# A change to a kernel

A Trainium2 kernel in raw Bass. Each change is traced through the code before it is run; then its result is given, and at the end why.

## The inputs

From the reference program:

~~~python
D_MODEL = 1024
BATCH = 1
SEQ = 1024
DEPTH = 1
D_MIX = D_MODEL
SSM_WIDTH = D_MIX // 2
SSM_GROUP = 16
SSM_GROUPS = SSM_WIDTH // SSM_GROUP
SSM_STATE = 64
MLA_HEADS = 4
QK_NOPE = 128
QK_ROPE = 64
QK_DIM = QK_NOPE + QK_ROPE
V_HEAD = 128
MLA_WIDTH = MLA_HEADS * V_HEAD
Q_LORA = 256
KV_LORA = 128
PLE_DIM = 256
ROPE_THETA = 10000.0
Q_BLOCK = 128
LN_EPS = 1e-5
RMS_EPS = 1e-6
DT_MIN = 1e-3
DT_MAX = 1e-1
MAX_POS_OFFSET = 4096
DEEPNORM_ALPHA = (2 * DEPTH) ** 0.25
DEEPNORM_BETA = (8 * DEPTH) ** -0.25
IN_SPLITS = (SSM_WIDTH, SSM_WIDTH, Q_LORA, KV_LORA, QK_ROPE, MLA_WIDTH)
D_IN = sum(IN_SPLITS)
IN_SPLIT_POINTS = tuple(int(v) for v in np.cumsum(IN_SPLITS)[:-1])
GRID_W = 64
HEAD_DIM = 64
N_HEADS_DIL = 8
N_HEADS_NA = 8
WIDTH_DIL = N_HEADS_DIL * HEAD_DIM
WIDTH_NA = N_HEADS_NA * HEAD_DIM
DIL_PATTERNS = ((128, 1), (512, 4), (2048, 16))
QUERY_BLOCK = 64
NA_ROWS_MAX = 8
NA_COLS = 16
T5_BUCKETS = 32
T5_MAX_DISTANCE = 1024
D_FF = 2816
CONV_WIDTH = 3
def setup_inputs(seed=0):
    out = dict(first_inputs(seed))
    for name, value in second_inputs(seed + 1).items():
        if name != "x":
            out[name + "_2"] = value
    return out
def setup_inputs(seed=0):
    import zlib
    import numpy as np
    out = dict(_drawn_inputs(seed))
    spreads = {}
    factors = {'a_re': 64.0,
     'a_im': 64.0,
     'log_dt': 64.0,
     'b_re': 64.0,
     'b_im': 64.0,
     'c_re': 64.0,
     'c_im': 64.0,
     'b_glu': 8.0,
     'q_norm_g': 8.0,
     'kv_norm_g': 8.0,
     'g_mix_2': 8.0,
     'g_ffn_2': 3.758,
     'conv_b_2': 8.0,
     'g_final_2': 2.704}
    for name, (base, spread) in spreads.items():
        noise = np.random.default_rng([zlib.crc32(name.encode()), seed]).standard_normal(out[name].shape)
        drawn = base * np.exp(spread * noise) if base else spread * noise
        out[name] = __import__('jax').numpy.asarray(drawn.astype(out[name].dtype))
    for name, factor in factors.items():
        out[name] = (out[name] * factor).astype(out[name].dtype)
    return out
~~~

## The kernel

This version passes the check below. Parts that the changes do not touch are left out, as marked.

~~~python
import math
from contextlib import ExitStack
import numpy as np
import concourse.bass as bass
from concourse import mybir
F32 = mybir.dt.float32
I32 = mybir.dt.int32
F32R = mybir.dt.float32r
ALU = mybir.AluOpType
ACT = mybir.ActivationFunctionType
P = 128
SEQ = 1024
D = 1024
FT = D // P
BANK = 512
PAGE = 1024
RING = 4
PAGES, FRONT = 50, 12
# ... lines 19 to 22 left out
PAIRS = GROUPS // 2
STEP = P // GC
# ... lines 25 to 28 left out
N_UP = 22
# ... lines 30 to 43 left out
def program(nc, t, out):
    with ExitStack() as ctx:
        sems = {}
        def S(name):
            if name not in sems:
                sems[name] = ctx.enter_context(nc.semaphore(name))
            return sems[name]
        front = ctx.enter_context(nc.sbuf_tensor("front", [P, FRONT * PAGE], F32))
        back = ctx.enter_context(nc.sbuf_tensor("back", [P, (PAGES - FRONT) * PAGE], F32))
        pages_at = nc.sbuf_base - PAGES * PAGE * 4
        def cols(a, b, parts=P):
            if b <= FRONT * PAGE:
                return front[0:parts, a:b]
            return back[0:parts, a - FRONT * PAGE:b - FRONT * PAGE]
        def rounded_pages(name, a, n):
            return [nc.alloc_sbuf_tensor_at(f"{name}_{k}", [P, PAGE], F32R, offset=pages_at + at * PAGE * 4)[:, :]
                    for k, at in enumerate(range(a, a + n) if isinstance(a, int) else a)]
        ps = ctx.enter_context(nc.psum_tensor("ps", [P, 8, BANK], F32))
        def sb(name, cols, dt=F32):
            return ctx.enter_context(nc.sbuf_tensor(f"sb_{name}", [P, cols], dt))
        def page(a, n=1, off=0):
            return cols(a * PAGE + off, (a + n) * PAGE + off)
        def pages(a, n):
            return page(a, n).rearrange("p (k t) -> p k t", k=n)
        def two(b):
            return ps[:, b:b + 2, :].rearrange("p a b -> p (a b)")
# ... lines 70 to 75 left out
        ada = sb("ada", 48)
# ... lines 77 to 139 left out
        VTR = pages(16, 4)
        MRG, GT = pages(20, FT), pages(38, 2)
        U2_G, P1_G, U3_G, S2_G = (cols(40 * PAGE + BANK * k, 40 * PAGE + BANK * (k + 1)) for k in range(4))
        ACTV, UPB, UPC = pages(20, 6), pages(38, 2), pages(18, 2)
        ACT_BACK = [42, 43, 44, 45, 46, 47, 48, 49, 28, 29, 30, 31, 26, 27, 18, 19]
# ... lines 145 to 151 stand in the diff
                 .rearrange("p (k t) -> p k t", k=FT) for n, a in (("h_high", 4), ("h_low", 42))]
        HH, HL = ([x[:, k, :] for k in range(FT)] for x in H_ALL)
        WR = rounded_pages("w_parts", 34, 4)
        WR_LAST = rounded_pages("w_parts_last", 42, 2)
        WR_1 = rounded_pages("w_parts_1", 36, 4)
        MH, ML = rounded_pages("mix_high", (15, 46, 48, 49, 42, 43, 44, 45), 8), \
            rounded_pages("mix_low", (16, 17, 18, 19, 24, 25, 26, 27), 8)
        UH, UL = rounded_pages("u_high", (12, 13, 14, 20, 21, 22, 23, 40), 8), \
            rounded_pages("u_low", (16, 17, 18, 19, 24, 25, 26, 27), 8)
        GATE_FIRST = rounded_pages("gate_first", 20, 2)
        AR = rounded_pages("ffn_parts", (32, 33, 40, 41, 12, 13, 14, 15), 8)
        WR_UP = rounded_pages("up_parts", (16, 17, 34, 36, 35, 37), 6)
        def rounded(name, a, n):
# ... lines 165 to 170 stand in the diff
        TG_HIGH = [of_half(rounded(f"tg_high{i}", a, 2)) for i, a in enumerate((26, 22, 12))] + \
# ... lines 172 to 177 stand in the diff
        T_LOW = [of_half(rounded(f"t_low{i}", a, 2)) for i, a in enumerate((30, 40, 14))] + \
            [quarter(rounded("t_low3", 42, 4).rearrange("p (k t) -> p k t", k=4), 0, 1)]
        BH = rounded_pages("branch_high", (12, 13, 14, 15, 32, 33, 40, 41), 8)
        BL = rounded_pages("branch_low", (28, 29, 30, 31, 16, 17, 18, 19), 8)
        WR_GATES = rounded_pages("gate_parts", (34, 36, 35, 37, 32, 33), 6)
        gate_spill = nc.dram_tensor("gates", (16, P, SEQ), F32, kind="Internal").ap()
        act_spill = nc.dram_tensor("activations", (16, P, SEQ), F32, kind="Internal").ap()
        x_spill = nc.dram_tensor("residual", (D, SEQ), F32, kind="Internal").ap()\
# ... lines 186 to 259 left out
        def attention_dve(dve, A, bufs, items, per_turn, turns, scale, before):
            SBUF, PTB = bufs
            n, step, used = len(items), 0, 0
            for what in steps_of(items, per_turn, turns):
# ... lines 264 to 266 left out
                if isinstance(what, str):
                    _, dst, times = turns[int(what)]
# ... lines 269 to 356 left out
        def dl_pe(pe):
            for u in range(DL_UNITS + DL_OUT):
                if u < DL_UNITS:
                    hp, b = divmod(u, 8)
                    first = dl_window(b)[0]
# ... lines 362 to 607 left out
        def spread_tiles(pe, x, bank=4):
# ... lines 609 to 612 left out
        def norm_pe(pe, N, kts, src, ones_, centered, T, ready=None, parts=FT):
# ... lines 614 to 626 left out
        ADDED = {"rms_ffn": 7, "final": 4}
# ... lines 628 to 630 left out
            return tiles_to("rms_ffn", 0) + SUMMED.index(N) + k - ADDED[N] + 1
        def square_act(act, N, k, src, T):
            if k - 2 >= ADDED[N]:
                act.wait_ge(S("norm_square_used"), summed_to(N, k - 2))
            elif k >= 2:
                act.wait_ge(S("tile_added"), added_to(N, k - 2))
            act.activation(T[k % 2], src(k), ACT.Square).then_inc(S("norm_square"), 1)
        def square_dve(dve, N, k, T):
            if k == 0:
                return
            dve.wait_ge(S("norm_square"), squares_to(N, k + 1))
            if k >= 2:
                dve.wait_ge(S("tile_added"), added_to(N, k - 1))
            dve.tensor_tensor(T[2], T[0] if k == 1 else T[2], T[k % 2], ALU.add).then_inc(S("tile_added"), 1)
# ... lines 645 to 660 left out
            return tiles_to("rms_ffn", 0) + 2 + h
# ... lines 662 to 730 left out
        def rstd_dve(dve, N, kts, src, centered, T, between=None):
# ... lines 732 to 804 left out
        B_V2 = B_QK1 + 16
        B_QK2 = B_V2 + 4
        B_MERGE = B_QK2 + 16
        B_WOUT2 = B_MERGE + 24
# ... lines 809 to 833 stand in the diff
        up_dve = [("t", 1), ("t", 2), ("t", 4), ("t", 3), ("left_v", 0), ("right_v", 0), ("left_g", 0), ("right_g", 0),
                  ("s1", 2), ("left_v", 1), ("right_v", 1), ("s4", 2), ("left_g", 1), ("right_g", 1), ("c11", 2),
                  ("s1", 3), ("c22", 2)]
        up_act = [("v", 0), ("g", 0), ("gelu", 0), ("v", 1), ("p1", 2), ("g", 1), ("u2", 2), ("gelu", 1), ("u3", 2)]
        for n_ in range(FIRST + 1, N_GATES + 1):
            gates_dve += [("s4", n_)] * (n_ < N_GATES) + [("c12", n_ - 1)]
            gates_act += [("c21", n_ - 1), ("g", n_ - 1)] + [("p1", n_)] * (n_ < N_GATES) + [("v", n_ - 1)]
            if n_ < N_GATES:
                gates_dve += [("c11", n_)] + [("s1", n_ + 1)] * (n_ + 1 < N_GATES) + [("c22", n_)]
                gates_act += [("u2", n_), ("u3", n_)]
        for n_ in range(FIRST + 1, N_UP + 1):
            up_dve += [("s4", n_)] * (n_ < N_UP) + [("left_g", n_ - 1), ("right_g", n_ - 1), ("c12", n_ - 1)] + \
                [("left_v", n_ - 1), ("right_v", n_ - 1)]
            up_act += [("c21", n_ - 1), ("g", n_ - 1)] + [("p1", n_)] * (n_ < N_UP) + [("gelu", n_ - 1), ("v", n_ - 1)]
# ... lines 848 to 871 stand in the diff
            at = kk % N_UP
            return ACTV[:, (16 + at) % 6, :] if at < 6 else page(ACT_BACK[at - 6])
        @block.sync
        def _(sp):
            def load(b, q, src, cols=PAGE):
                sp.dma_start(ring[:, b % RING, 0:cols], src).then_inc(S(f"w_landed{b % RING}"), 16)
            def loads(base, first, srcs):
                for j, (src, cols) in enumerate(srcs):
                    if not (isinstance(first, int) and first + j < RING):
                        sp.wait_ge(S("w_used"), first + (j - RING + 1))
                    load(base + j, None, src, cols)
            def tile_of(w, m):
                return (w[bass.ds(m, 1)].rearrange("a p n -> (a p) n"), w.shape[2])
# ... lines 885 to 895 left out
            loads(B_GLU, B_GLU, [tile_of(t["w_glu"], m) for m in range(2)])
            loads(B_PP, B_PP, [tile_of(t["w_pp"], m) for m in range(2)])
            def slot_free(b):
                o = b - RING
# ... lines 900 to 906 stand in the diff
            def stage(b0, per, its, srcs):
                for j, (src, cols) in enumerate(srcs(0)):
                    name, count = slot_free(b0 + j)
                    sp.wait_ge(S(name), count)
                    load(b0 + j, None, src, cols)
                if its > 1:
                    kinds = KINDS[b0 - B_WOUT:b0 - B_WOUT + per]
                    more = {"w_split": kinds.count("split"), "raw_used": kinds.count("raw")}
                    with sp.Fori(1, its) as i:
                        for j, (src, cols) in enumerate(srcs(i)):
                            name, count = slot_free(b0 + per + j)
                            sp.wait_ge(S(name), i * more[name] + (count - more[name]))
                            load(b0 + j, None, src, cols)
# ... lines 920 to 944 left out
            for hp in range(4):
                if hp >= 2:
                    sp.wait_ge(S("na_scores_read"), 16 * (hp - 1))
                for i in range(2):
                    for r in range(16):
                        first = min(max(r - 4, 0), 8)
# ... lines 951 to 976 left out
            sp.wait_ge(S("tile_done"), GATES.done(N_GATES - 1, 5))
# ... lines 978 to 982 left out
            first_gates(1)
            for m in range(4, 8):
                branch_block(m)
# ... lines 986 to 992 stand in the diff
                if 4 <= n < 20:
                    sp.wait_ge(S("ffn_ready"), n - 3)
                    sp.wait_ge(S("spilled"), 32 + 16 * (n - 4))
# ... lines 996 to 1011 left out
        def _(pool):
# ... lines 1013 to 1059 left out
            for k in range(4):
# ... lines 1061 to 1063 left out
                pool.tensor_tensor(ML[k], GS[:, k, :], MH[k].bitcast(F32), ALU.subtract).then_inc(S("gs_split"), 1)
            pool.wait_ge(S("mla_out"), 32)
            pool.dma_start(PT_IN, t["pT"].rearrange("(k p) t -> p k t", p=P)).then_inc(S("p_landed"), 16)
            def split(b, i=0, per=0):
                n, more = nth(b), KINDS[b - B_WOUT:b - B_WOUT + per].count("split")
                pool.wait_ge(S(f"w_landed{b % RING}"), i * (16 * per // RING) + 16 * (b // RING + 1))
# ... lines 1070 to 1075 stand in the diff
                    pool.wait_ge(S("tile_done"), UP.all_done() - 4 + 2 * (b - B_DOWN))
                elif b == B_DOWN + N_UP - 1:
                    pool.wait_ge(S("ffn_split"), N_UP + 8)
                elif b >= B_DOWN + 2:
                    pool.wait_ge(S("down_used"), 2 * (b - B_DOWN) - 2)
                raw = ring[:, b % RING, :]
                parts = WR_1 if b < B_V1 else WR if b < B_DOWN + N_UP - 1 else [None, WR_LAST[0], None, WR_LAST[1]]
# ... lines 1083 to 1085 left out
                pool.tensor_tensor(parts[2 + n % 2], raw, parts[n % 2].bitcast(F32),
                                   ALU.subtract).then_inc(S("w_split"), 1)
            def split_stage(b0, per, its):
                kinds = KINDS[b0 - B_WOUT:b0 - B_WOUT + per]
                for j in range(per):
                    if kinds[j] == "split":
                        split(b0 + j)
                if its > 1:
                    with pool.Fori(1, its) as i:
                        for j in range(per):
                            if kinds[j] == "split":
                                split(b0 + j, i, per)
# ... lines 1098 to 1135 left out
            def split_sums(X, free):
                split0 = parts_before(X)
                for s, (n, p) in enumerate(X.order):
                    parts, src = block_parts(X, s), block_weights(X, n, p)
                    pool.wait_ge(S("w_high"), split0 + s + 1)
                    pool.tensor_tensor(parts[:, BANK:], src, parts[:, 0:BANK].bitcast(F32), ALU.subtract)\
                        .then_inc(S("w_split"), 1)
                    if p == 1:
                        a11, a21, a22, s2 = (block_weights(X, n, x) for x in (1, 5, 4, 6))
                        second = X.base + 2 * n + 1
# ... lines 1146 to 1160 stand in the diff
            for b in range(B_DOWN, B_DOWN + N_UP):
                split(b)
        @block.scalar
        def _(act):
# ... lines 1165 to 1185 left out
            def z(tile, dst, func):
                act.wait_ge(S("z_tile"), tile + 1)
                src = two(2 * (tile % 2))
                if tile < 4:
                    dst = dst.rearrange("p (s n) -> p n s", s=STEP)
# ... lines 1191 to 1282 left out
            def high(k, ready, count, src):
                act.wait_ge(S(ready), count)
                act.activation(HH[k], src[:, k, :], ACT.Copy).then_inc(S("h_high"), 1)
# ... lines 1286 to 1336 left out
            for j in range(2):
                act.wait_ge(S("dil_v_tiles"), j + 1)
                act.activation(DVT[:, j, :], two(2 * j), ACT.Copy).then_inc(S("dil_v_act"), 1)
# ... lines 1340 to 1345 left out
                    .then_inc(S("na_v_act"), 1)
            qk_tiles("na", 40)
            na_act(act)
            def part_high(X, s):
# ... lines 1350 to 1355 stand in the diff
                b = X.base + 2 * n + (p == 4)
# ... lines 1357 to 1363 stand in the diff
            def partial(X, n, p, dst, before):
                act.wait_ge(S("tile_done"), X.done(n, p))
                if before:
                    act.wait_ge(S("block_dve"), before)
                act.activation(dst, ps[:, up_bank(n), :], ACT.Copy).then_inc(S("block_act"), 1)
            def gate_whole(i):
                act.wait_ge(S("tile_done"), i + 1)
                if i >= 2:
                    act.wait_ge(S("gates_out"), 32)
                act.activation(GT[:, i % 2, :], two(2 * i), ACT.Sigmoid).then_inc(S("block_act"), 1)
# ... lines 1374 to 1377 left out
                act.wait_ge(S("tile_done"), GATES.done(n, 4))
# ... lines 1379 to 1399 left out
            for s in range(1, n_parts + 1):
                n, p = GATES.order[s - 1]
                first, last = n == FIRST, n == N_GATES - 1
# ... lines 1403 to 1418 left out
                if last and p in (7, 5):
                    act.wait_ge(S("tile_done"), GATES.done(n, 7))
                    for k in range(2):
                        branch_high(k + (2 if p == 5 else 0))
# ... lines 1423 to 1437 stand in the diff
                act.wait_ge(S("norm_scaled"), tiles_to("rms_ffn", k + 1))
                act.activation(HH[k], HV2[:, k, :], ACT.Identity, scale=gains[:, 8 + k:9 + k], bias=ada[:, 24 + k:25 + k])\
                    .then_inc(S("h_high"), 1)
            for k in range(FT):
                act.activation(HV2[:, k, :], HV2[:, k, :], ACT.Identity, scale=gains[:, 8 + k:9 + k],
                               bias=ada[:, 24 + k:25 + k]).then_inc(S("norm_ready"), 1)
# ... lines 1444 to 1472 left out
                act.wait_ge(S("tile_done"), UP_TILE + half + 1)
# ... lines 1474 to 1483 left out
            act.wait_ge(S("tile_done"), UP_TILE + 3)
# ... lines 1485 to 1510 left out
                        act.wait_ge(S("tile_done"), UP_TILE + 4)
# ... lines 1512 to 1517 left out
                    act.wait_ge(S("tile_done"), UP.done(n, 6))
# ... lines 1519 to 1522 left out
            act.wait_ge(S("tile_done"), UP.all_done())
            act.wait_ge(S("spilled"), 32 + 16 * 16)
            def bring_back(g):
                first, n = BACK_GROUPS[g]
# ... lines 1527 to 1546 left out
        def _(dve):
# ... lines 1548 to 1659 left out
            while m < CHUNKS:
                t1 = page(28, 1).rearrange("p (q n) -> p q n", q=PAIRS)[:, :, 0:m]
                t2 = page(29, 1).rearrange("p (q n) -> p q n", q=PAIRS)[:, :, 0:m]
# ... lines 1663 to 1811 left out
                dve.tensor_tensor(HL[k], H4[:, k % 4, :], HH[k].bitcast(F32), ALU.subtract).then_inc(S("h_split"), 1)
# ... lines 1813 to 1819 left out
            def low(base, src, ready=None, tiles=range(FT)):
                for k in tiles:
                    if ready:
                        ready(k)
                    dve.wait_ge(S("h_high"), base + k + 1)
                    dve.tensor_tensor(HL[k], src(k), HH[k].bitcast(F32), ALU.subtract)\
                        .then_inc(S("h_split"), 1)
# ... lines 1827 to 1840 left out
            na_dve(dve)
            dve.wait_ge(S("ada_read"), 5)
            tt(ada[:, 32:48], ada_raw[:, 32:48], VV("b_ada")[:, 32:48], ALU.add)
            link(dve.scalar_tensor_tensor(gains[:, 8:16], ada[:, 32:40], 1.0, VV("g_ffn"), ALU.add, ALU.mult))
# ... lines 1845 to 1856 stand in the diff
                dve.wait_ge(S("block_act"), X.act[given, n])
                dve.tensor_tensor(out_[:, t * BANK:(t + 1) * BANK], ps[:, up_bank(n) + (1 if p == 2 else 2), :],
                                  part, ALU.add).then_inc(S("block_dve"), 1)
            def gate_t(i, x, terms):
                for j, (op, y) in enumerate(terms):
                    dve.tensor_tensor(TG_SUM[i - 1], x if j == 0 else TG_SUM[i - 1], y.bitcast(F32), op)\
                        .then_inc(S("block_dve"), 1)
                    dve.wait_ge(S("block_dve"), GATES.dve[f"t{i}", j])
            def gate_t_low(at, i):
                dve.wait_ge(S("h_high"), FT + at)
# ... lines 1867 to 1879 left out
            dve.wait_ge(S("tile_done"), 1)
# ... lines 1881 to 1883 left out
            dve.wait_ge(S("tile_done"), 4)
# ... lines 1885 to 1891 left out
            for n in range(FIRST + 1, N_GATES):
# ... lines 1893 to 1899 left out
                    branch_low(0)
                c_sum(GATES, n, 5, GT[:, 1, :], 1, U3_G, "u3")
            branch_low(1)
# ... lines 1903 to 1909 stand in the diff
                dve.wait_ge(S("branch_tile"), m + 1)
                dve.tensor_tensor(a, a, two(bank), ALU.mult).then_inc(S("branch_read"), 1)
# ... lines 1912 to 1925 stand in the diff
            def t_sum(i, dst, a, b):
                dve.tensor_tensor(dst, a, b, ALU.subtract).then_inc(S("block_dve"), 1)
                dve.wait_ge(S("block_dve"), UP.dve["t", i])
            def t_low(i):
                dve.wait_ge(S("h_high"), H_UP + i)
                dve.tensor_tensor(T_LOW[i - 1], T_SUM[i - 1] if i < 4 else quarter(HV2, 1, 0),
                                  T_HIGH[i - 1].bitcast(F32), ALU.subtract).then_inc(S("h_split"), 1)
# ... lines 1933 to 1969 left out
            for n in range(FIRST + 1, N_UP):
# ... lines 1971 to 1978 left out
                else:
                    dve.wait_ge(S("tile_done"), UP.done(n, 7))
# ... lines 1981 to 1986 left out
            c_sum(UP, N_UP - 1, 3, UPC[:, 0, :], 1, U2_, "u2")
            taps(N_UP - 1, 0, UPC[:, 0, :])
            activated(N_UP - 1)
# ... lines 1990 to 1996 stand in the diff
                                                 ALU.mult, ALU.add).then_inc(S("x4_ready"), 1)
                if N_UP + 4 <= kk < N_UP + 8:
                    square_dve(dve, "final", kk - N_UP - 4, TEMPS_4)
# ... lines 2000 to 2017 left out
        def _(pe):
# ... lines 2019 to 2073 left out
            def tile3(bank, slot, give_back=None, waits=None, between=None, step=None):
                ready = None if waits is None else lambda k: pe.wait_ge(S("h_split"), waits + k + 1)
                return products(bank, WR[slot], WR[2 + slot], HH, HL, give_back, ready, None, between, step)
# ... lines 2077 to 2162 left out
            pe.sem_inc(S("w_used"), 1)
# ... lines 2164 to 2172 left out
            pe.sem_inc(S("w_used"), 1)
# ... lines 2174 to 2183 left out
            pe.sem_inc(S("w_used"), 1)
# ... lines 2185 to 2195 left out
                    pe.sem_inc(S("w_used"), 1)
# ... lines 2197 to 2210 left out
                    pe.sem_inc(S("w_used"), 1)
# ... lines 2212 to 2258 left out
            def values_turned(A, s):
                if A == "na":
                    src, bank = lambda j: VTR[:, j, s * P:(s + 1) * P], 5 + s % 2
                else:
                    bank = 5 + s % 3
                    if s < 8:
                        src = lambda j: DVT[:, j, :].rearrange("p (i x r) -> p r i x", i=2, r=4)[:, s // 2, s % 2, :]
                    else:
                        first = P * (s - 7) - 64 if s < 15 else (0, 1, 6, 7)[s - 15] * P
# ... lines 2268 to 2280 left out
                    tile3(2 * (m % 2), n % 2, "w_used" if m else None,
                          between=(lambda: ada_column(a0 + m - 1, "raw_used")) if m else None)\
# ... lines 2283 to 2323 left out
                pe.sem_inc(S("w_used"), 1)
# ... lines 2325 to 2337 left out
            def block_input(X, p, k):
                if p < 4:
                    t_ = slice(BANK, PAGE) if p == 3 else slice(0, BANK)
# ... lines 2341 to 2343 left out
            def block_products(X, inputs, free):
                for s, (n, p) in enumerate(X.order):
# ... lines 2346 to 2361 left out
                    parts = block_parts(X, s)
                    for k in range(4):
                        high, low = block_input(X, p, k)
                        for q, (at, x) in enumerate(((0, high), (0, low), (BANK, high))):
                            mm = pe.matmul(o, parts[:, at + k * P:at + (k + 1) * P], x,
                                           start=p in (1, 2, 5) and k == 0 and q == 0, stop=k == 3 and q == 2,
                                           skip_group_check=True)
                    mm.then_inc(S("tile_done"), 1)
# ... lines 2370 to 2375 left out
                    mm = tile3(2 * i, n % 2, "w_used")
                else:
                    mm = products(0, *GATE_FIRST, HH, HL)
                mm.then_inc(S("tile_done"), 1)
            pe.wait_ge(S("tile_done"), 4)
            pe.sem_inc(S("w_used"), 1)
            block_products(GATES, {7: FT + 1, 6: FT + 2, 5: FT + 3, 4: FT + 4},
                           ("block_act", (GATES.act["s", 1], GATES.act["s", 3])))
            for m in range(8):
                n, bank = nth(B_MERGE + 2 * N_GATES + m), 4 * (m % 2)
# ... lines 2386 to 2391 left out
                for k in range(FT):
                    if m == 0:
                        pe.wait_ge(S("h_split"), H_BRANCH + k + 1)
                    for q, (w_, x_) in enumerate(((0, BH), (0, BL), (2, BH))):
                        for nt in range(2):
                            mm = pe.matmul(ps[:, bank + k // 4 * 2 + nt, :], WR[n % 2 + w_][:, k * P:(k + 1) * P],
                                           x_[k][:, nt * BANK:(nt + 1) * BANK],
                                           start=k % 4 == 0 and q == 0, stop=k % 4 == 3 and q == 2)
                            if m and k == 0 and q == 0 and nt == 0:
                                mm.then_inc(S("w_used"), 1)
                mm.then_inc(S("branch_tile"), 1)
# ... lines 2403 to 2423 stand in the diff
                    for m in range(2):
                        n = nth(B_UP + m)
                        pe.wait_ge(S("w_split"), n + 1)
                        for k in range(FT):
                            pe.wait_ge(S("h_split" if late else "h_high"), H_FFN + k + 1)
# ... lines 2429 to 2436 left out
                            mm.then_inc(S("tile_done"), 1)
# ... lines 2438 to 2442 left out
                tile3(4 + 2 * half, n % 2, "w_used").then_inc(S("tile_done"), 1)
            block_products(UP, {5: H_UP + 1, 6: H_UP + 2, 7: H_UP + 3, 4: H_UP + 4},
                           ("block_dve", (UP.dve["right_g", 0], UP.dve["right_g", 1])))
            order = [(0, (0, 1)), (1, (0, 1)), (0, (2, 3)), (1, (2, 3))] + [(kk, range(4)) for kk in range(2, 2 * N_UP - 4)]
            def down(kk, m, halves):
                k, n = kk % N_UP, nth(B_DOWN + kk // 2)
                parts = WR if kk < 2 * N_UP - 2 else [None, WR_LAST[0], None, WR_LAST[1]]
# ... lines 2450 to 2484 left out
def kernel(**inputs):
# ... lines 2486 to 2494 left out
    def cols(v):
        return v.reshape(-1, P).T
# ... lines 2497 to 2559 left out
        "w_out_2": tiled(g["w_out_2"][0]),
# ... lines 2561 to 2574 left out
~~~

## The check

Each version is built for the chip and then run in the instruction-level simulator with its race detector on. The run must end, and the outputs must be finite and agree with the reference within bounds. A version can fail by a data race, a semaphore race, a deadlock, NaN or inf, wrong values, a read of memory that it has not written, or a refusal by the build. The simulator fills memory that was never written with NaN and refuses most reads of bytes that still belong to an earlier tile. The race detector takes semaphore waits and drains, with what follows from them, as order. Queue order serves between TensorE's matmuls and transposes, except in the row-tile case below; on another engine it does not order a compute instruction's write after an earlier compute instruction's read, whatever the distance. It also counts as data races, when nothing orders them, two engines on one PSUM bank and 32-partition quadrant, reads included; two matmuls from different row tiles of one tiling mode into one bank and quadrant; and two Pool instructions in which different Q7 cores both read or both write the same 16 partitions, the cores being counted from each operand's start partition. A wait on an engine's compute instruction covers its earlier compute instructions. Most reads of SBUF or PSUM bytes last written under another tensor's name are refused, padding included.

## Change 1, to the kernel above

~~~diff
--- before.py
+++ after.py
@@ -145,7 +145,7 @@
         BACK_GROUPS = ((0, 4), (4, 4), (8, 4), (12, 2), (14, 2))
         U2_, P1_, U3_, S2_ = (cols(26 * PAGE + BANK * k, 26 * PAGE + BANK * (k + 1)) for k in range(4))
         TEMPS_4 = (page(38), page(39), page(16))
-        TEMPS_5 = (page(28), page(29), page(30))
+        TEMPS_5 = (page(39), page(40), page(41))
         HV, HV2, H4 = pages(24, FT), pages(20, FT), pages(16, 4)
         X3, X4 = pages(12, FT), pages(4, FT)
         H_ALL = [nc.alloc_sbuf_tensor_at(n, [P, FT * PAGE], F32R, offset=pages_at + a * PAGE * 4)[:, :]
@@ -165,6 +165,8 @@
             return nc.alloc_sbuf_tensor_at(name, [P, n * PAGE], F32R, offset=pages_at + a * PAGE * 4)[:, :]
         def quarter(view, k, t):
             return view[:, 4 * k:4 * k + 4, t * BANK:(t + 1) * BANK]
+        def half_of_page(a, i):
+            return cols(a * PAGE + i * BANK, a * PAGE + (i + 1) * BANK)
         def of_half(x):
             return x.rearrange("p (k t) -> p k t", k=4)
         TG_SUM = [of_half(page(a, 2)) for a in (20, 24, 14)] + [quarter(pages(42, 4), 0, 1)]
@@ -172,6 +174,11 @@
             [quarter(rounded("tg_high3", 4, 4).rearrange("p (k t) -> p k t", k=4), 0, 1)]
         TG_LOW = [of_half(rounded(f"tg_low{i}", a, 2)) for i, a in enumerate((20, 24, 14))] + \
             [quarter(rounded("tg_low3", 42, 4).rearrange("p (k t) -> p k t", k=4), 0, 1)]
+        WR_OUT = rounded_pages("out_parts", (34, 36, 35, 37, 32, 33), 6)
+        MRG_R = nc.alloc_sbuf_tensor_at("merged_parts", [P, FT * PAGE], F32R, offset=pages_at + 20 * PAGE * 4)[:, :]\
+            .rearrange("p (k t) -> p k t", k=FT)
+        OUT_T2, OUT_T3 = (of_half(rounded(f"out_t{i}", a, 2)) for i, a in ((2, 28), (3, 30)))
+        S2_OUT = [half_of_page(38, i) for i in range(2)]
         T_SUM = [of_half(page(a, 2)) for a in (30, 40, 14)]
         T_HIGH = [of_half(rounded(f"t_high{i}", a, 2)) for i, a in enumerate((28, 32, 12))] + \
             [quarter(rounded("t_high3", 4, 4).rearrange("p (k t) -> p k t", k=4), 0, 1)]
@@ -809,25 +816,36 @@
         B_UP = B_WOUT2 + 8
         B_DOWN = B_UP + 2 * N_UP
         KINDS = ["split", "raw"] * 16 + (["split"] * 4 + ["split", "raw"] * 8) * 2 + \
-            ["split"] * 4 + ["summed"] * 12 + ["split"] * (8 + 8 + 4) + ["summed"] * (2 * N_UP - 4) + ["split"] * N_UP
+            ["split"] * 4 + ["summed"] * 12 + ["split"] * 8 + ["summed"] * 8 + ["split"] * 4 + ["summed"] * (2 * N_UP - 4) + ["split"] * N_UP
         assert len(KINDS) == B_DOWN + N_UP - B_WOUT
         FIRST, N_GATES = 2, 8
         class Blocks:
-            def __init__(self, base, end, tile0, sum0, dve, dve0, act, act0):
-                self.base, self.end, self.order = base, end, []
-                for n in range(FIRST, end):
-                    self.order += [(n, p) for p in (1, 6, 2, 7, 5, 4)]
-                    if n > FIRST:
-                        self.order.insert(-5, (n - 1, 3))
-                self.order.append((end - 1, 3))
+            def __init__(self, base, first, order, tile0, sum0, dve, dve0, act, act0):
+                self.base, self.first, self.order = base, first, order
                 self.at = {x: i for i, x in enumerate(self.order)}
-                self.tiles, self.sums = tile0 + 2 * FIRST, sum0
+                self.tiles, self.sums = tile0 + 2 * first, sum0
                 self.dve = {x: dve0 + i + 1 for i, x in enumerate(dve)}
                 self.act = {x: act0 + i + 1 for i, x in enumerate(act)}
             def done(self, n, p):
                 return self.tiles + self.at[n, p] + 1
             def all_done(self):
                 return self.tiles + len(self.order)
+        def in_turn(end):
+            order = []
+            for n in range(FIRST, end):
+                order += [(n, p) for p in (1, 6, 2, 7, 5, 4)]
+                if n > FIRST:
+                    order.insert(-5, (n - 1, 3))
+            return order + [(end - 1, 3)]
+        OUT_ORDER = [(n, p) for g in (0, 2) for p in (1, 2, 5, 6, 7, 4, 3) for n in (g, g + 1)]
+        out_dve = [("t1", k) for k in range(4)] + [(x, k) for k in range(4, 7) for x in ("t3", "t2", "t4")] + \
+            [("s1", 0), ("s1", 1)] + [(x, 7) for x in ("t3", "t2", "t4")] + \
+            [(x, n) for x in ("p1", "s4", "b", "c22", "u2", "u3") for n in (0, 1)] + [("s1", 2), ("s1", 3)] + \
+            [(x, n) for x in ("c21", "c12") for n in (0, 1)] + \
+            [(x, n) for x in ("p1", "s4", "b", "c22", "u2", "u3", "c21", "c12") for n in (2, 3)]
+        OUT_PARTS = [x for k in range(4) for x in (("b", k), ("t1", k))] + [("b", k) for k in range(4, 8)] + \
+            [("t2", 0), ("t3", 0), ("t4", 0)]
+        OUT_TILES = (1, 3, 0, 2, 5, 7, 4, 6)
         gates_dve = [("t3", i) for i in range(3)] + [("t2", i) for i in range(2)] + [("t1", i) for i in range(3)] + \
             [("s1", 2)] + [("t4", i) for i in range(3)] + [("s4", 2), ("c11", 2), ("s1", 3), ("c22", 2)]
         gates_act = [("s", i) for i in range(4)] + [(x, 2) for x in ("p1", "u2", "u3")]
@@ -848,24 +866,30 @@
             if n_ < N_UP:
                 up_dve += [("c11", n_)] + [("s1", n_ + 1)] * (n_ + 1 < N_UP) + [("c22", n_)]
                 up_act += [("u2", n_), ("u3", n_)]
-        GATES = Blocks(B_MERGE, N_GATES, 0, 0, gates_dve, 0, gates_act, 0)
-        UP = Blocks(B_UP, N_UP, GATES.all_done(), 2 * (N_GATES - FIRST), up_dve, len(gates_dve), up_act, len(gates_act))
-        UP_TILE = GATES.all_done()
-        H_BRANCH, H_MERGED, H_FFN, H_UP = FT + 4, 2 * FT + 4, 3 * FT + 4, 4 * FT + 4
+        GATES = Blocks(B_MERGE, FIRST, in_turn(N_GATES), 0, 0, gates_dve, 0, gates_act, 0)
+        OUT = Blocks(B_WOUT2, 0, OUT_ORDER, GATES.all_done(), 2 * (N_GATES - FIRST), out_dve, len(gates_dve), (), 0)
+        UP = Blocks(B_UP, FIRST, in_turn(N_UP), OUT.all_done(), OUT.sums + 8, up_dve, len(gates_dve) + len(out_dve),
+                    up_act, len(gates_act))
+        UP_TILE = OUT.all_done()
+        H_BRANCH, H_MERGED = FT + 4, 2 * FT + 4
+        H_FFN = H_MERGED + len(OUT_PARTS)
+        H_UP = H_FFN + FT
+        OUT_PART = {x: H_MERGED + i + 1 for i, x in enumerate(OUT_PARTS)}
         def whole(b):
             return KINDS[:b - B_WOUT].count(KINDS[b - B_WOUT])
         def nth(b):
-            return whole(b) + len(GATES.order) * (b >= B_MERGE + 2 * N_GATES) + len(UP.order) * (b >= B_DOWN)
+            return whole(b) + len(GATES.order) * (b >= B_MERGE + 2 * N_GATES) + len(OUT.order) * (b >= B_UP) + \
+                len(UP.order) * (b >= B_DOWN)
         def parts_before(X):
-            return nth(X.base + 2 * FIRST - 1) + 1
+            return nth(X.base + 2 * X.first - 1) + 1
         def centred_up(n, h):
             return UP.act["vg"[h], n]
         def block_weights(X, n, p):
             a, b = (ring[:, (X.base + 2 * n + j) % RING, :] for j in range(2))
             return {1: a[:, 0:BANK], 7: a[:, 0:BANK], 2: a[:, BANK:], 3: a[:, BANK:],
-                    5: b[:, 0:BANK], 4: b[:, BANK:], 6: S2_ if X is UP else S2_G}[p]
+                    5: b[:, 0:BANK], 4: b[:, BANK:], 6: S2_ if X is UP else S2_G if X is GATES else S2_OUT[n % 2]}[p]
         def block_parts(X, s):
-            return (WR_UP if X is UP else WR_GATES)[s % 6]
+            return (WR_UP if X is UP else WR_GATES if X is GATES else WR_OUT)[s % 6]
         def up_bank(n):
             return 4 * (n % 2)
         def act_at(kk):
@@ -900,7 +924,7 @@
                 if o < B_WOUT:
                     return "w_used", o + 1
                 if KINDS[o - B_WOUT] == "summed":
-                    X = UP if o >= B_UP else GATES
+                    X = UP if o >= B_UP else OUT if o >= B_WOUT2 else GATES
                     n, half = divmod(o - X.base, 2)
                     return "w_split", parts_before(X) + X.at[n, 4 if half else 3] + 1
                 return ("w_split" if KINDS[o - B_WOUT] == "split" else "raw_used"), nth(o) + 1
@@ -986,7 +1010,8 @@
                 second_gate(m - 2)
             second_gate(6)
             second_gate(7)
-            stage(B_WOUT2, 4, 2, lambda i: [tile_of(t["w_out_2"], i * 4 + j) for j in range(4)])
+            for m in range(FT):
+                stage(B_WOUT2 + m, 1, 1, lambda i: [tile_of(t["w_out_2"], m)])
             stage(B_UP, 4, 1, lambda i: [tile_of(t["w_up"], j) for j in range(4)])
             for n in range(FIRST, N_UP):
                 stage(B_UP + 2 * n, 2, 1, lambda i: [tile_of(t["w_up"], 2 * n + j) for j in range(2)])
@@ -1070,6 +1095,8 @@
                 if (n >= 2 or per) and b < B_DOWN:
                     if 0 <= b - B_MERGE - 2 * N_GATES < 2:
                         pool.wait_ge(S("tile_done"), GATES.all_done() - 4 + 2 * (b - B_MERGE - 2 * N_GATES))
+                    elif B_UP <= b < B_UP + 2:
+                        pool.wait_ge(S("tile_done"), OUT.all_done() - 2 + 2 * (b - B_UP))
                     else:
                         pool.wait_ge(S("w_used"), i * more + (B_WOUT + whole(b) - 1))
                 elif B_DOWN <= b < B_DOWN + 2:
@@ -1146,15 +1173,18 @@
                         pool.wait_ge(S(f"w_landed{second % RING}"), 16 * (second // RING + 1))
                         pool.wait_ge(S("w_split"), split0 + s + 1)
                         pool.tensor_tensor(a11, a11, a21, ALU.subtract).then_inc(S("block_sum"), 1)
-                        pool.wait_ge(S("block_sum"), X.sums + 2 * (n - FIRST) + 1)
-                        pool.wait_ge(S("block_dve"), X.dve["s4", n - 1] if n > FIRST else free)
+                        pool.wait_ge(S("block_sum"), X.sums + 2 * (n - X.first) + 1)
+                        if X is OUT:
+                            pool.wait_ge(*((S("gate_used"), 7) if n < 2 else (S("block_dve"), X.dve["s4", n - 2])))
+                        else:
+                            pool.wait_ge(S("block_dve"), X.dve["s4", n - 1] if n > FIRST else free)
                         pool.tensor_tensor(s2, a22, a11, ALU.subtract).then_inc(S("block_sum"), 1)
             for b in range(1, 4):
                 split(B_MERGE + b)
             split_sums(GATES, 1)
             for b in range(8):
                 split(B_MERGE + 2 * N_GATES + b)
-            split_stage(B_WOUT2, 4, 2)
+            split_sums(OUT, None)
             for b in range(4):
                 split(B_UP + b)
             split_sums(UP, UP.dve["t", 3])
@@ -1350,6 +1380,8 @@
                 n, p = X.order[s]
                 if s >= 6:
                     act.wait_ge(S("tile_done"), X.tiles + s - 5)
+                elif X is OUT:
+                    act.wait_ge(S("branch_tile"), 7 if s < 2 else 8)
                 elif X is GATES or s >= 2:
                     early = s < 2 if X is GATES else s < 4
                     act.wait_ge(S("tile_done"), X.tiles - (1 if early else 0))
@@ -1357,7 +1389,7 @@
                 if p in (1, 2, 4):
                     act.wait_ge(S(f"w_landed{b % RING}"), 16 * (b // RING + 1))
                 elif p in (6, 7):
-                    act.wait_ge(S("block_sum"), X.sums + 2 * (n - FIRST) + (1 if p == 7 else 2))
+                    act.wait_ge(S("block_sum"), X.sums + 2 * (n - X.first) + (1 if p == 7 else 2))
                 else:
                     act.wait_ge(S("block_dve"), X.dve["s4" if p == 3 else "s1", n])
                 act.activation(block_parts(X, s)[:, 0:BANK], block_weights(X, n, p), ACT.Copy).then_inc(S("w_high"), 1)
@@ -1423,15 +1455,40 @@
             act.wait_ge(S("tile_done"), GATES.all_done())
             for k in range(4, FT):
                 branch_high(k)
-            for k in range(FT - 1):
+            for k in range(4):
+                act.wait_ge(S("gate_used"), k + 1)
+                act.activation(HH[k][:, 0:BANK], MRG[:, k, 0:BANK], ACT.Copy).then_inc(S("h_high"), 1)
+                act.wait_ge(S("block_dve"), OUT.dve["t1", k])
+                act.activation(HH[k][:, BANK:], MRG[:, k, 0:BANK], ACT.Copy).then_inc(S("h_high"), 1)
+            for k in range(4, 7):
                 high(k, "gate_used", k + 1, MRG)
+            part_high(OUT, 0)
+            part_high(OUT, 1)
             act.wait_ge(S("branch_tile"), 8)
-            act.dma_start(X3, x_spill).then_inc(S("back"), 16)
-            high(FT - 1, "gate_used", FT, MRG)
+            for i in range(2):
+                act.dma_start(X3[:, 4 * i:4 * i + 4, :], x_spill[:, 4 * i:4 * i + 4, :]).then_inc(S("back"), 16)
+            part_high(OUT, 2)
+            part_high(OUT, 3)
+            high(7, "gate_used", 8, MRG)
+            part_high(OUT, 4)
+            act.wait_ge(S("block_dve"), OUT.dve["t4", 7])
+            act.activation(OUT_T2, quarter(MRG, 1, 1), ACT.Copy).then_inc(S("h_high"), 1)
+            part_high(OUT, 5)
+            act.activation(OUT_T3, quarter(MRG, 0, 1), ACT.Copy).then_inc(S("h_high"), 1)
+            part_high(OUT, 6)
+            act.activation(quarter(MRG_R, 0, 0), quarter(MRG, 1, 0), ACT.Copy).then_inc(S("h_high"), 1)
             act.wait_ge(S("gains_made"), 2)
-            for k in range(FT):
+            squares = 0
+            for s in range(7, len(OUT.order) + 4):
+                if s < len(OUT.order):
+                    part_high(OUT, s)
+                if s >= 21 and squares < 4:
+                    act.wait_ge(S("x3_ready"), squares + 1)
+                    square_act(act, "rms_ffn", squares, lambda k: X3[:, OUT_TILES[k], :], TEMPS_5)
+                    squares += 1
+            for k in range(squares, FT):
                 act.wait_ge(S("x3_ready"), k + 1)
-                square_act(act, "rms_ffn", k, lambda k: X3[:, k, :], TEMPS_5)
+                square_act(act, "rms_ffn", k, lambda k: X3[:, OUT_TILES[k], :], TEMPS_5)
             act.dma_start(x_spill, X3).then_inc(S("spilled"), 16)
             root_act(act, "rms_ffn", TEMPS_5, 1)
             for k in range(FT):
@@ -1845,12 +1902,12 @@
             dve.sem_inc(S("gains_made"), 1)
             def sum_1(X, n):
                 a21, a22 = block_weights(X, n, 5), block_weights(X, n, 4)
-                dve.wait_ge(S("block_sum"), X.sums + 2 * (n - FIRST) + 1)
+                dve.wait_ge(S("block_sum"), X.sums + 2 * (n - X.first) + 1)
                 dve.tensor_tensor(a21, a21, a22, ALU.add).then_inc(S("block_dve"), 1)
             def sum_4(X, n):
                 a12, s2 = block_weights(X, n, 2), block_weights(X, n, 6)
                 dve.wait_ge(S("w_split"), parts_before(X) + X.at[n, 2] + 1)
-                dve.wait_ge(S("block_sum"), X.sums + 2 * (n - FIRST) + 2)
+                dve.wait_ge(S("block_sum"), X.sums + 2 * (n - X.first) + 2)
                 dve.tensor_tensor(a12, a12, s2, ALU.subtract).then_inc(S("block_dve"), 1)
             def c_sum(X, n, p, out_, t, part, given):
                 dve.wait_ge(S("tile_done"), X.done(n, p))
@@ -1903,7 +1960,22 @@
             c_sum(GATES, N_GATES - 1, 3, GT[:, 0, :], 1, U2_G, "u2")
             for k in range(2, FT):
                 branch_low(k)
-            for m in range(FT):
+            def out_low(what, dst, src, high):
+                dve.wait_ge(S("h_high"), OUT_PART[what])
+                dve.tensor_tensor(dst, src, high.bitcast(F32), ALU.subtract).then_inc(S("h_split"), 1)
+            def out_t(what, dst, a, b):
+                dve.tensor_tensor(dst, a, b, ALU.subtract).then_inc(S("block_dve"), 1)
+                dve.wait_ge(S("block_dve"), OUT.dve[what])
+            def out_sum(n, p, what, tile, t):
+                dve.wait_ge(S("tile_done"), OUT.done(n, p))
+                m, bank = 2 * n + tile, up_bank(n) + {1: 0, 6: 0, 7: 0, 4: 0, 2: 1, 5: 2, 3: 2}[p]
+                x = X3[:, m, t * BANK:(t + 1) * BANK]
+                dve.scalar_tensor_tensor(x, ps[:, bank, :], ada[:, 16 + m:17 + m], x, ALU.mult, ALU.add)\
+                    .then_inc(S("block_dve"), 1)
+                if what in ("c21", "c12"):
+                    dve.wait_ge(S("block_dve"), OUT.dve[what, n])
+                    dve.sem_inc(S("x3_ready"), 1)
+            def merged(m):
                 a, b, bank = MRG[:, m, :], GT[:, m % 2, :], 4 * (m % 2)
                 dve.wait_ge(S(f"landed{m // 4}"), 32)
                 dve.wait_ge(S(f"landed{2 + m % 2}"), 16 + 16 * (m // 2 + 1))
@@ -1912,14 +1984,54 @@
                 dve.tensor_tensor(b, b, two(bank + 2), ALU.mult).then_inc(S("branch_read"), 1)
                 dve.wait_ge(S("branch_read"), 2 * m + 2)
                 dve.tensor_tensor(a, a, b, ALU.add).then_inc(S("gate_used"), 1)
-                low(H_MERGED, lambda k: MRG[:, k, :], tiles=(m,))
-            dve.wait_ge(S("back"), 16)
-            for m in range(FT):
-                dve.wait_ge(S("wo2_tile"), m + 1)
-                dve.scalar_tensor_tensor(X3[:, m, :], two(2 * (m % 2)), ada[:, 16 + m:17 + m], X3[:, m, :],
-                                         ALU.mult, ALU.add).then_inc(S("x3_ready"), 1)
-                if m < ADDED["rms_ffn"]:
-                    square_dve(dve, "rms_ffn", m, TEMPS_5)
+            def quarter_t1_low(k):
+                out_low(("t1", k), HL[k][:, BANK:], MRG[:, k, 0:BANK], HH[k][:, BANK:])
+            def later_sums(k):
+                b11, b12 = MRG[:, k - 4, 0:BANK], MRG[:, k - 4, BANK:]
+                b21, b22 = MRG[:, k, 0:BANK], MRG[:, k, BANK:]
+                out_t(("t3", k), b12, b22, b12)
+                out_t(("t2", k), b22, b22, b11)
+                out_t(("t4", k), b21, b21, b22)
+            for k in range(4):
+                merged(k)
+                if k:
+                    quarter_t1_low(k - 1)
+                out_low(("b", k), HL[k][:, 0:BANK], MRG[:, k, 0:BANK], HH[k][:, 0:BANK])
+                out_t(("t1", k), MRG[:, k, 0:BANK], MRG[:, k, BANK:], MRG[:, k, 0:BANK])
+            for k in range(4, FT):
+                if k == 7:
+                    sum_1(OUT, 0)
+                    sum_1(OUT, 1)
+                merged(k)
+                if k == 4:
+                    quarter_t1_low(3)
+                out_low(("b", k), HL[k], MRG[:, k, :], HH[k])
+                later_sums(k)
+            out_low(("t2", 0), quarter(MRG_R, 1, 1), quarter(MRG, 1, 1), OUT_T2)
+            out_low(("t3", 0), quarter(MRG_R, 0, 1), quarter(MRG, 0, 1), OUT_T3)
+            dve.wait_ge(S("back"), 32)
+            for n in range(2):
+                out_sum(n, 1, "p1", 0, 0)
+            out_low(("t4", 0), quarter(MRG_R, 1, 0), quarter(MRG, 1, 0), quarter(MRG_R, 0, 0))
+            for g in (0, 2):
+                if g:
+                    for n in (g, g + 1):
+                        out_sum(n, 1, "p1", 0, 0)
+                for n in (g, g + 1):
+                    sum_4(OUT, n)
+                for p, what, tile, t in ((2, "b", 0, 0), (5, "c22", 1, 1), (6, "u2", 0, 1), (7, "u3", 1, 1)):
+                    for n in (g, g + 1):
+                        out_sum(n, p, what, tile, t)
+                if g == 0:
+                    sum_1(OUT, 2)
+                    sum_1(OUT, 3)
+                ready = 0
+                for p, what, tile, t in ((4, "c21", 1, 0), (3, "c12", 0, 1)):
+                    for n in (g, g + 1):
+                        out_sum(n, p, what, tile, t)
+                        if 2 * g + ready < ADDED["rms_ffn"]:
+                            square_dve(dve, "rms_ffn", 2 * g + ready, TEMPS_5)
+                        ready += 1
             dve.wait_ge(S("x3_ready"), 8)
             norm_dve(dve, "rms_ffn", FT, lambda k: X3[:, k, :], lambda k: HV2[:, k, :], False, TEMPS_5)
             low(H_FFN, lambda k: HV2[:, k, :], lambda k: dve.wait_ge(S("norm_ready"), tiles_to("rms_ffn", k + 1)))
@@ -1990,7 +2102,7 @@
             for kk in range(4, 2 * N_UP):
                 if kk == N_UP + 1:
                     dve.wait_ge(S("down_used"), N_UP)
-                    dve.wait_ge(S("back"), 32)
+                    dve.wait_ge(S("back"), 48)
                     for j in range(4):
                         x = X4[:, j, :]
                         dve.scalar_tensor_tensor(x, two(2 * j), ada[:, 40 + j:41 + j], x,
@@ -2403,21 +2515,36 @@
             pe.wait_ge(S("branch_tile"), 8)
             pe.sem_inc(S("w_used"), 1)
             pe.wait_ge(S("branch_read"), 14)
-            def wo2_body(i):
-                first = isinstance(i, int) and i == 0
-                for j in range(4):
-                    n = nth(B_WOUT2 + j)
-                    pe.wait_ge(S("w_split"), i * 4 + (n + 1))
-                    if not (first and j < 2):
-                        pe.wait_ge(S("x3_ready"), i * 4 + (j - 1))
-                    start = first and j == 0
-                    tile3(2 * (j % 2), n % 2, None if start else "w_used", H_MERGED if start else None)\
-                        .then_inc(S("wo2_tile"), 1)
-            wo2_body(0)
-            with pe.Fori(1, 2) as i:
-                wo2_body(i)
-            pe.wait_ge(S("wo2_tile"), 8)
-            pe.sem_inc(S("w_used"), 1)
+            def out_input(p, k):
+                if p < 4:
+                    t_ = slice(BANK, PAGE) if p == 3 else slice(0, BANK)
+                    return [x[k if p == 1 else 4 + k][:, t_] for x in (HH, HL)]
+                if p == 5:
+                    return HH[k][:, BANK:], HL[k][:, BANK:]
+                if p == 4:
+                    return MRG_R[:, k, 0:BANK], MRG_R[:, 4 + k, 0:BANK]
+                return (OUT_T2[:, k, :], MRG_R[:, 4 + k, BANK:]) if p == 6 else (OUT_T3[:, k, :], MRG_R[:, k, BANK:])
+            for s, (n, p) in enumerate(OUT.order):
+                pe.wait_ge(S("w_split"), parts_before(OUT) + s + 1)
+                given = {6: ("p1", n), 7: ("u2", n), 4: ("u3", n), 3: ("c22", n),
+                         1: ("c21", n - 2), 2: ("b", n - 2), 5: ("c12", n - 2)}[p]
+                if given[1] >= 0:
+                    pe.wait_ge(S("block_dve"), OUT.dve[given])
+                o = ps[:, up_bank(n) + {1: 0, 6: 0, 7: 0, 4: 0, 2: 1, 5: 2, 3: 2}[p], :]
+                parts = block_parts(OUT, s)
+                if n == 1 and p == 1:
+                    pe.wait_ge(S("branch_read"), 16)
+                for k in range(4):
+                    if n == 0:
+                        part = {1: ("b", k), 2: ("b", 4 + k), 3: ("b", 4 + k), 5: ("t1", k),
+                                6: ("t2", 0), 7: ("t3", 0), 4: ("t4", 0)}[p]
+                        pe.wait_ge(S("h_split"), OUT_PART[part])
+                    high, low = out_input(p, k)
+                    for q, (at, x) in enumerate(((0, high), (0, low), (BANK, high))):
+                        mm = pe.matmul(o, parts[:, at + k * P:at + (k + 1) * P], x,
+                                       start=p in (1, 2, 5) and k == 0 and q == 0, stop=k == 3 and q == 2,
+                                       skip_group_check=True)
+                mm.then_inc(S("tile_done"), 1)
             sum_pe(pe, "rms_ffn", TEMPS_5)
             def up_first():
                 for late in (False, True):
~~~

### Trace

1. Hunks in order.
- TEMPS_5 moves to pages 39-41.
- New names: WR_OUT (34,36,35,37,32,33), MRG_R (20-27), OUT_T2 (28-29), OUT_T3 (30-31), S2_OUT (halves of 38).
- KINDS marks the eight w_out_2 blocks "summed". Blocks takes `first` and `order`. OUT gets 28 products, with new bases for `tile_done`, `block_sum`, `block_dve` and `h_split`.
- slot_free, SP staging, Pool split and split_sums follow OUT.
- Scalar side: part_high, the merged copies, two `back` DMAs, squares in OUT_TILES order.
- Vector side: out_low, out_t, out_sum, sum_1, sum_4. The late `back` wait goes 32 to 48.
- PE: wo2_body is replaced by the OUT loop. `wo2_tile` and 8 `w_used` increments go.

2. `h_high` against `h_split` order. Scalar emits b0,t1_0,...,b3,t1_3, b4,b5,b6, then b7, t2,t3,t4: 15. Vector emits b0; t1_0,b1; t1_1,b2; t1_2,b3; t1_3,b4; b5,b6,b7; t2,t3,t4: 15. Both match OUT_PARTS (8+4+3), so H_FFN = H_MERGED+15 holds.

3. `block_dve`. Vector issues t1 x4, then t3,t2,t4 for k=4,5,6, s1 0 and 1 at `if k == 7`, t3,t2,t4 for 7, p1, s4, b, c22, u2, u3, s1 2 and 3, c21, c12, then group 2. This is out_dve entry for entry.

4. Parts parity. Split blocks before B_UP: 16+24+4+8 = 52. GATES.order is 36+5+1 = 42 and OUT.order 28, so nth(B_UP) = 122, even, and it writes pages 34 and 36. The last uses are s=24 (34), 25 (36), 26 (35), 27 (37). Waits of all_done-2 and all_done cover them. Branch m=6 has n=92, pages 34/36, and s=0,1 wait `branch_tile` 7. Pages 35, 37, 32, 33 wait 8, which also frees BH's 32 and 33.

5. `w_used`. wo2_body gave 7 increments plus one after its loop. `whole(b)` drops by 8 for the split UP blocks too. The counts agree.

6. Ring. Block n=2 reuses n=0's slots: half 0 waits for the split of (0,3), s=12, half 1 for (0,4), s=10. These are the last readers of a12 and a22. S2_OUT[0] is rewritten for n=2 after `X.dve["s4", 0]`, and Pool's own w_split wait covers its earlier read. Its first write waits `gate_used` 7, the last use of page 38 as GT.

7. Names. MRG_R(0,0) is written by scalar, (1,1), (0,1), (1,0) by vector, and each is waited for before PE reads it. OUT_T2 and OUT_T3 are written by scalar after t4 of k=7, hence after `branch_tile` 8 released BL. Page 39 is last GT at `gate_used` 8, and pages 40, 41 leave BH at `branch_tile` 8. The squares come later than both.

8. Algebra. p7 takes a11-a21, p6 a22-(a11-a21), p5 a21+a22, p3 a12-S2. T1=b12-b11, T2=b22-T1, T3=b22-b12, and T4 is stored as b21-T2, so bank 0 adds P4. Tile 2n gets P1+P2 and U2+(P5+P3); tile 2n+1 gets P5+U3 and U3+P4. Values are right. Completion order 1,3,0,2,5,7,4,6 equals OUT_TILES.

9. PSUM. n=0 starts in banks 0-2 after `branch_read` 14, n=1 in banks 4-6 after 16. `given` holds p6 for p1, p7 for u2, p4 for u3, p3 for c22, and the next group's 1, 2, 5 for c21, b, c12 of n-2. spread_tiles defaults to bank 4, which now holds n=3. The summed square 6 follows c21 of n=3 on vector, so bank 4 has been read; the exact sum_pe lines are left out.

10. Deadlock at k=7. Vector waits for `block_sum` 1 and 3 above OUT.sums. Pool needs scalar's part_high 0 and 1, which follow `gate_used` 7, already given. No cycle. At square_dve(1), vector waits for the second square, after part_high(22), which needs s=16; that needs b of n=0, already counted. For square 3, s=18 needs c12 of n=0, already counted. t4's high needs only tile s=0. Everything advances.

11. `back`: two DMAs make 32, the final reload 48. Both printed waits agree, and each is a full total, so no partial mix can satisfy it.

12. Same-engine order on vector, first place: `out_low(("b", k), HL[k][:, 0:BANK], MRG[:, k, 0:BANK], ...)` then `out_t(("t1", k), MRG[:, k, 0:BANK], ...)`. The second writes what the first reads, and the wait on `block_dve` stands after the write. For k>=4 the t3 wait stands between. For k<4 no semaphore does. The writer also reads those very bytes in place. The printed scalar loops have the same shape: `act.activation(HH[k], HV2[:, k, :]` then `act.activation(HV2[:, k, :], HV2[:, k, :]`, with no wait between. That the passing kernel runs this is evidence about the detector, not proof, so this place stays partly open.

13. Second place: out_sum p1 writes X3 tile 2n, columns 0-511, and b reads and rewrites it. b waits for tile (n,2), s=2, while PE first waits for p1 at s=6, so no semaphore orders the pair. Between p1 and b of n=0 the other p1, t4's low and two sum_4 stand; between those of n=2 the other p1 and two sum_4 do. The Trainium skill's VectorE page reports that one intervening Vector operation removes a stale read on the chip. Here too the write is in place. The other chains are ordered: u3 after c22 through PE's u2 wait, c12 after u2 through p7.

14. Weighing. Counts, slots, banks, algebra and progress close. What remains is vector self-ordering in steps 12 and 13: both in place, the first shaped like scalar code that runs clean, the second separated by several instructions. The riskiest new access is `out_t(("t1", k), ...)` over MRG; nothing printed orders it by semaphore, and the detector's reading of in-place order decides it. The forecast is a narrow pass, with a data race the main alternative.

Verdict before the run: it passes the check (chance of passing: 55 in 100).

### Result

The version failed with a semaphore race.

~~~text
SemaphoreRace: Activation (I-3952) increments semaphore 146:w_high from 94 to 95 and is not ordered after Pool (I-1942)'s wait for it >= 94, which can be met by Pool (I-1940) (incremented it to 94) and also by this update: on hardware the wait may pass after either.
~~~

## Trying a fix

Scalar's raise of `w_high` from 94 to 95 is not ordered after Pool's wait for 94. The split blocks before OUT number 16+24+4+8 = 52 and GATES.order has 42 products, so `parts_before(OUT)` is 94. Raise 94 is Pool's own, for branch block m=7, and raise 95 is `part_high(OUT, 0)`. The new line `act.wait_ge(S("branch_tile"), 7 if s < 2 else 8)` lets that copy start once m=6 is finished, which frees pages 34 and 36 but says nothing of block m=7's split. Scalar's raise can then stand in for Pool's, and the subtraction may read an unfinished high part. The repair must put scalar behind that split. Its subtraction follows the wait and raises `w_split` to 94, so a wait for that count before s=0 orders this raise and all later scalar ones. The return to Pool at B_UP is already ordered by Pool's wait for 122.

~~~diff
--- before.py
+++ after.py
@@ -1382,4 +1382,6 @@
                     act.wait_ge(S("tile_done"), X.tiles + s - 5)
                 elif X is OUT:
+                    if s == 0:
+                        act.wait_ge(S("w_split"), parts_before(X))
                     act.wait_ge(S("branch_tile"), 7 if s < 2 else 8)
                 elif X is GATES or s >= 2:
~~~

Raise 95 now follows Pool's wait for 94 through `w_split` 94. Pool raises `w_split` to 95 only after scalar's `w_high` 95, so the new wait brings no race of its own. Block m=7's split needs only earlier branch work, so no cycle appears. The remaining risk is a fault hidden so far: vector's in-place t1 after its own read of MRG, or b after p1 on X3, which steps 12 and 13 left open. Chance of passing: 62 in 100.

The patched version failed with a data race.

~~~text
RaceCondition: Single-core race (core 0)
READ(back) without proper synchronization with prior op WRITE(back) which is DVE instruction #1126, but this READ is only synchronized with DVE instructions through #1123.
Prior Instruction I-7239 : DVE TensorScalarPtr wait:S[tile_done]>=47 out=[dt.float32@back_set:[[38912, 128], [1, 512]]] in=[dt.float32@ps_set:[[4096, 128], [1, 512]], dt.float32@sb_ada_set+16:[[48, 128], [1, 1]], dt.float32@back_set:[[38912, 128], [1, 512]]] op0=AluOpType.mult reverse0=False op1=AluOpType.add reverse1=False apply_transpose=False is_tensor_scalar_addr=False is_scalar_tensor_tensor=True is_tensor_tensor_scan=False negate_second_output=False  update:S[block_dve]++1
[cut]
~~~

### A second try, on top of the first

The first fault is gone and one that it hid now shows. With `OUT.tiles` at 46, `tile_done` 47 is product (0,1), so prior instruction #1126 is p1 of n=0, writing columns 0 to 511 of X3 tile 0. The reader is cut from the message; the code makes it very likely vector's b of n=0, which reads those columns as its addend. Counting back from #1126, #1125 and #1124 are the two low parts and #1123 is t4 of k=7. Scalar waits for t4 before the high part that t4's low awaits, hence 1123. Tile (0,2) is made before PE waits for any p1, as step 13 found, so only vector's queue stands between. Group 2 has the same pair. The repair must make b wait for its own p1; u3 and c12 are already ordered through products 7 and 3.

~~~diff
--- before.py
+++ after.py
@@ -1973,4 +1973,6 @@
                 m, bank = 2 * n + tile, up_bank(n) + {1: 0, 6: 0, 7: 0, 4: 0, 2: 1, 5: 2, 3: 2}[p]
                 x = X3[:, m, t * BANK:(t + 1) * BANK]
+                if what == "b":
+                    dve.wait_ge(S("block_dve"), OUT.dve["p1", n])
                 dve.scalar_tensor_tensor(x, ps[:, bank, :], ada[:, 16 + m:17 + m], x, ALU.mult, ALU.add)\
                     .then_inc(S("block_dve"), 1)
~~~

Each b now waits for the count that its own p1 raised, in both groups, and that p1 stands earlier in the same queue, so the wait cannot deadlock and no count changes. All raises of `block_dve` come from vector, those after the wait being ordered by it. The t1 writes of step 12 run earlier and were not reported. Remaining risk lies in the later squares, sums and page reuse, partly in left-out lines. Chance of passing: 72 in 100.

The patched version passed the check.

The pass confirms both waits together. The run after the first try showed the `w_high` wait alone removing its message; the second wait was run only beside it, and group 2's half was not tested apart. The reader is cut from the data race message, so that it is `b` rests on the code and on this pass. The bound of 1123 needs no scalar wait: `out_t` makes vector itself wait for t4 of k=7. This is a cure, though not run on a chip. It gives up the overlap of `part_high(OUT, 0)` with the last branch block's split. That Pool copies, waits and then subtracts there rests partly on left-out lines.

## Why change 1 failed

For a wait for at least a count, an increment that the wait did not count but that can stand in for a counted one is safe only when it is ordered after the wait or after the increments that the wait counted. Before the change Pool alone split the w_out_2 blocks, so no Activation increment came at this boundary, and Pool's queue kept its own in turn.

The second fault has another rule. A Vector read of bytes that an earlier Vector instruction wrote needs a wait or a drain that orders it after the write, directly or through another engine. The other p1, a low part and two `sum_4` stood between, and that distance did not serve. The old code gave each tile one `scalar_tensor_tensor`, so no such pair of sums on `X3` existed.

On a chip, a wait passed early lets Pool's subtraction start without a proven copy. The GPSIMD page's stale read concerns a different core's partitions, so harm is unclear.

The trace in hindsight. Step 4 stood beside the first fault. It computed that "Branch m=6 has n=92, pages 34/36, and s=0,1 wait `branch_tile` 7" and used this for buffers only. No step listed the `w_high` counter, though steps 2, 3 and 5 recounted `h_high`, `block_dve` and `w_used`. Asking what orders `part_high(OUT, 0)` after the split of m = 7 would have shown it.

Step 13 found the second fault and left it half closed: it saw that "no semaphore orders the pair", then let the instructions between weigh for a pass. The run after the first try reported a read that was not ordered after that p1. The patched version adds a wait for `b` only and passes, so `u3` and `c12` needed none of their own, as step 13 held.

Step 14 was false where it said that what remained was vector self-ordering: the boundary on `w_high` was open too. It also named the `t1` write as the riskiest new access, and neither message concerned it.

Step 12's suspicion, `out_low(("b", k), ...)` then `out_t(("t1", k), ...)`, stands unchanged in the patched version, so the check does not object; the chip is not settled by that.

To carry over. When work on a counted semaphore moves from one engine to another, check at the boundary that the new engine's first increment is ordered after the old engine's last wait on it, or after the increments that this wait counted, besides checking that the totals agree. When one Vector sum is split into several on the same bytes, see that a wait or a drain orders each later sum after the earlier one, and add a wait only where no chain, such as one through PE, already does so; instructions between are not order.
